# A change to a kernel

A Trainium2 kernel in raw Bass. Each change is traced through the code before it is run; then its result is given, and at the end why.

## The inputs

From the reference program:

~~~python
D_MODEL = 1024
BATCH = 1
SEQ = 256
DEPTH = 2
HEAD_DIM = 64
N_HEADS_A = D_MODEL // (2 * HEAD_DIM)
N_HEADS_B = D_MODEL // (2 * HEAD_DIM)
N_HEADS_C = D_MODEL // (2 * HEAD_DIM)
A_WIDTH = N_HEADS_A * HEAD_DIM
B_WIDTH = N_HEADS_B * HEAD_DIM
HYB_IN = 3 * A_WIDTH + 3 * B_WIDTH + N_HEADS_B
DIFF_QK = 2 * N_HEADS_C * HEAD_DIM
DIFF_V = N_HEADS_C * 2 * HEAD_DIM
D_FF = 2816
CONV_WIDTH = 3
ROPE_THETA = 10000.0
DILATED_PATTERNS = ((128, 1), (512, 4), (2048, 16))
BLOCK_Q = 128
NORM_EPS = 1e-6
SUBLN_EPS = 1e-5
N_EVEN = (DEPTH + 1) // 2
N_ODD = DEPTH // 2
CHUNK = 64
Q_BLOCK = 128
EPS = 1e-6
A_HEADS = 8
A_NOPE = 64
A_ROPE = 32
A_VDIM = 64
A_QLORA = 256
A_KVLORA = 128
B_HEADS = 4
B_DIM = 64
POOL_WINDOWS = (2, 4, 8, 16)
POOL_CH = 64
A_WIDTH_2 = A_HEADS * A_VDIM
B_WIDTH_2 = B_HEADS * B_DIM
C_WIDTH = len(POOL_WINDOWS) * POOL_CH
D_MIX = A_WIDTH_2 + B_WIDTH_2 + C_WIDTH
A_IN = A_QLORA + A_KVLORA + A_ROPE
B_IN = 3 * B_WIDTH_2
D_IN = A_IN + B_IN + C_WIDTH
def setup_inputs(seed=0):
    out = dict(first_inputs(seed))
    for name, value in second_inputs(seed + 1).items():
        if name != "x":
            out[name + "_2"] = value
    return out
def setup_inputs(seed=0):
    import zlib
    import numpy as np
    out = dict(_drawn_inputs(seed))
    spreads = {}
    factors = {'q_norm_g_2': 5.3,
     'kv_norm_g_2': 3.049,
     'final_g_2': 21.821,
     'pool_scale_2': 2.824,
     'b_group_2': 15.222}
    for name, (base, spread) in spreads.items():
        noise = np.random.default_rng([zlib.crc32(name.encode()), seed]).standard_normal(out[name].shape)
        drawn = base * np.exp(spread * noise) if base else spread * noise
        out[name] = __import__('jax').numpy.asarray(drawn.astype(out[name].dtype))
    for name, factor in factors.items():
        out[name] = (out[name] * factor).astype(out[name].dtype)
    return out
~~~

## The kernel

This version passes the check below. Parts that the changes do not touch are left out, as marked.

~~~python
import math
import numpy as np
import concourse.bass as bass
from concourse import mybir
from contextlib import ExitStack
F32 = mybir.dt.float32
F32R = mybir.dt.float32r
ALU = mybir.AluOpType
ACT = mybir.ActivationFunctionType
AX = mybir.AxisListType
P = 128
S = 256
NT = S // P
D = 1024
KT = D // P
HD = 64
DFF = 2816
FT = DFF // P
# ... lines 19 to 21 left out
EG = NE // NG
DE = 256
LAYERS = 2
CH = 2048
RING = 3
AHEAD = 2
# ... lines 28 to 35 left out
C_HYB = 1
C_HYB_OUT = C_HYB + 12
C_FFN = [C_HYB_OUT + 4, 0]
C_DIFF = C_FFN[0] + 3 * NFB
C_DIFF_OUT = C_DIFF + 12
C_FFN[1] = C_DIFF_OUT + 4
# ... lines 42 to 47 left out
S_LAYER = [C_LAYER[0], C_LAYER[0] + C_MOE]
# ... lines 49 to 51 left out
CAP = 64
NPAIR = NE // 2
# ... lines 54 to 82 left out
    at, out = 0, {}
# ... lines 84 to 87 left out
SMALL, SMALL_N = _columns([
# ... lines 89 to 99 left out
T_TILES = [8, 8, 8, 8, 8, 8] + [8, 3, 8, 8] * LAYERS
T_BASE = [sum(T_TILES[:q]) for q in range(len(T_TILES) + 1)]
# ... lines 102 to 106 left out
T_L0, T_L0O, T_F0, T_L1, T_L1O, T_F1 = range(6)
def t_layer(l, j):
    return 6 + 4 * l + j
def build(nc, x, stream, router, small, const, fgain, out):
    es = ExitStack()
    with es:
        def sb(name, shape, dt=F32):
            return es.enter_context(nc.sbuf_tensor(name, shape, dt))
        def sem(name):
            return es.enter_context(nc.semaphore(name))
        ring_at = -(-nc.sbuf_base // 32) * 32
        raw = sb("raw", [P, RING, CH])
        wh = sb("w_high", [P, RING, CH], F32R)
        wl = sb("w_low", [P, RING, CH], F32R)
        h = sb("residual", [P, NT, D])
        tok_at = -(-nc.sbuf_base // 32) * 32
        tok = sb("tok", [P, NT, D])
        xh_at = -(-nc.sbuf_base // 32) * 32
        xh = sb("x_high", [P, KT, S], F32R)
        xl = sb("x_low", [P, KT, S], F32R)
# ... lines 127 to 133 stand in the diff
        v_at = -(-nc.sbuf_base // 32) * 32
        v = sb("v", [P, NT, D])
        qk_tok_at = -(-nc.sbuf_base // 32) * 32
        qk_tok = sb("qk_tok", [P, NT, 512])
        rope_a_at = -(-nc.sbuf_base // 32) * 32
        rope_a = sb("rope_a", [P, NT, 512])
        rope_b_at = -(-nc.sbuf_base // 32) * 32
        rope_b = sb("rope_b", [P, NT, 512])
        c_tok_at = -(-nc.sbuf_base // 32) * 32
# ... lines 143 to 147 left out
        sm_at = -(-nc.sbuf_base // 32) * 32
        sm = sb("scores_masked", [P, 2, 384])
        probs_at = -(-nc.sbuf_base // 32) * 32
        probs = sb("probs", [P, 4, 384])
        pr, prT = probs[:, 0:2, :], probs[:, 2:4, :]
# ... lines 153 to 158 stand in the diff
        gh = sb("hid_high", [P, 2, 2, S], F32R)
        gl = sb("hid_low", [P, 2, 2, S], F32R)
        sml = sb("small_sb", [P, SMALL_N])
        con = sb("const_sb", [P, CONST_N])
        fg_at = -(-nc.sbuf_base // 32) * 32
        fg = sb("final_gain", [P, D])
        ssq = sb("ssq", [P, NT, 2])
        rstd = sb("rstd", [P, NT])
# ... lines 167 to 192 left out
        def over(name, shape, dt, at):
            return nc.alloc_sbuf_tensor_at(name, shape, dt, offset=at)
        half_at = [[(ring_at if i < 9 else ch_at - 9 * 4 * CH) + (2 * i + half) * 2 * CH for half in range(2)] for i in range(12)]
        half_at += [[tok_at, tok_at + 2 * CH], [probs_at + 4 * CH, qk_tok_at], [fg_at, rope_a_at]]
        half_at += [[rope_b_at, probs_at + 2 * CH], [xh_at + 4 * CH, xh_at + 6 * CH]]
        slot = [[over(f"expert_part{i}_{half}", [P, CH // 2], F32, half_at[i][half]) for half in range(2)]
# ... lines 199 to 204 stand in the diff
        pos, share_over = kept[:, 0:NT * LANES], kept[:, NT * LANES:]
        xg = [over(f"slots_x{i}", [P, KT, 4 * CAP], F32, xh_at + i * 4 * KT * 4 * CAP) for i in range(2)]
        pick = over("pick", [P, 2, NT, 4 * CAP], F32R, probs_at)
        spread = over("spread", [P, 3, NT, P], F32R, sm_at)
        ys_high = over("result_high", [P, D], F32R, rope_b_at)
        ys_low = over("result_low", [P, D], F32R, probs_at + 2 * CH)
        hidT = over("hid_turned", [P, 2, P], F32, c_tok_at)
        turner = over("turner", [P, NT, P + 2 * NE], F32R, c_tok_at + 4 * 2 * P)
        m_gate = over("expert_gate", [P, DE], F32, sT_at + 8 * DE)
        m_hidden = over("expert_hid", [P, DE], F32, sT_at + 12 * DE)
# ... lines 215 to 221 left out
        B = [es.enter_context(nc.psum_tensor(f"bank{i}", [P, 512], F32)) for i in range(8)]
        x_in = [sem(f"x_in{t}") for t in range(NT)]
        head_in, const_in, small_in, fg_in, out_done = map(sem, (
            "const_head_in", "const_in", "small_in", "fg_in", "out_done"))
        gain_in, gained_ready = map(sem, ("gain_columns_in", "gained_ready"))
        half_in = [[sem(f"chunk_in{i}_{part}") for part in range(2)] for i in range(RING)]
        w_high, w_low, chunk_used = map(sem, ("w_high_ready", "w_low_ready", "chunk_used"))
        ssq_ready, rstd_ready, tok_ready = map(sem, ("ssq_ready", "rstd_ready", "tok_ready"))
        pool_step = sem("pool_step")
        t_done, t_high, t_low = map(sem, ("t_done", "t_high_ready", "t_low_ready"))
        h_ready, bank_done = sem("h_ready"), sem("bank_done")
        dve_step, act_step = sem("dve_step"), sem("act_step")
        qk_tok_ready, qk_tr, qkT_ready, v_ready = map(sem, ("qk_tok_ready", "qk_transposed", "qkT_ready", "v_ready"))
        rows_done, fmask_ready = sem("forget_rows_done"), sem("forget_mask_ready")
        f_z, f_neg, f_ln, negc_ready = map(sem, ("forget_z_ready", "forget_neg_ready", "forget_ln_ready", "neg_c_ready"))
# ... lines 237 to 242 stand in the diff
            "expert_silu_ready", "expert_hid_ready", "expert_hid_transposed", "expert_hid_turned"))
        zero_ready = sem("zero_ready")
        slot_in = [[sem(f"expert_part_in{i}_{half}") for half in range(2)] for i in range(SLOTS)]
        part_used = sem("expert_part_used")
        lanes_ready, place_done, pick_ready, turner_ready, spread_done, spread_ready, comb_ready, route_ready = map(sem, (
            "lanes_ready", "places_done", "pick_ready", "turner_ready", "spread_done", "spread_ready", "combine_ready",
            "route_ready"))
        tok_high_ready, tok_low_ready, gx_done, x_even, x_odd = map(sem, (
            "tok_high_ready", "tok_low_ready", "slots_gathered", "slots_even_ready", "slots_odd_ready"))
        ys_half_done, ys_high_ready, ys_ready, sc_done = map(sem, (
            "result_half_done", "result_high_ready", "result_ready", "scatter_done"))
        over_turn = [sem(f"overflow_turn{l}") for l in range(LAYERS)]
        over_in = [sem(f"overflow_chunk_in{l}") for l in range(LAYERS)]
        c_ssq_ready, c_rstd_ready, c_tok_ready, mla_group, mla_q_copied = map(sem, (
            "c_ssq_ready", "c_rstd_ready", "c_tok_ready", "mla_group_done", "mla_q_copied"))
        z_done, na_ready, nexp_ready, ln_ready, sp_ready, cum_done, d_ready, a_ready, spv_done = map(sem, (
            "stick_z_done", "stick_na_ready", "stick_exp_ready", "stick_ln_ready", "stick_sp_ready", "stick_cum_done",
            "stick_d_ready", "stick_a_ready", "stick_pv_done"))
        pool_d, pool_dT, pool_y = map(sem, ("pool_d_done", "pool_dT_ready", "pool_y_done"))
        router_in, router_high, router_low = map(sem, ("router_in", "router_high_ready", "router_low_ready"))
        r_products, r_bias = sem("router_products_done"), sem("router_bias_done")
        r_sub, r_exp, r_dif, r_exp2 = map(sem, (
# ... lines 265 to 269 left out
        def ps(name, a=0, b=None):
            lo, hi = SMALL[name]
            return sml[:, lo + a:hi if b is None else lo + b]
        ident = cs("ident")
        @block.sync
        def _(sync):
# ... lines 276 to 282 left out
            for c in range(1, RING):
                for part in range(2):
                    cols = slice(part * CH // 2, (part + 1) * CH // 2)
                    sync.dma_start(raw[:, c, cols], stream[c][:, cols]).then_inc(half_in[c][part], 16)
# ... lines 287 to 290 left out
            def load(c):
# ... lines 292 to 295 left out
                for part in range(2):
                    cols = slice(part * n, part * n + n)
                    sync.wait_ge(w_low, 2 * c - 2 * RING + part + 1)
                    sync.dma_start(raw[:, u, cols], stream[split_source(c)][:, cols]).then_inc(half_in[u][part], 16)
            def load_part(l, i):
# ... lines 301 to 303 left out
                elif at == ONCE_SLOTS_X:
                    sync.wait_ge(chunk_used, S_LAYER[l] + C_MOE)
# ... lines 306 to 315 left out
                else:
# ... lines 317 to 320 left out
                    else:
                        sync.wait_ge(chunk_used, final + 1)
# ... lines 323 to 326 left out
            for l in range(LAYERS):
                last = S_LAYER[l] + C_MOE - 1
# ... lines 329 to 338 left out
        def _(pool):
# ... lines 340 to 346 left out
            def rms(by_half=False, final=False, latent=False):
                order = HALVES[by_half]
                norm[0] += 1
                for t in range(NT):
                    pool.wait_ge(ssq_ready, 4 * norm[0] - 3 + order.index((t, 1)))
                    link(nc.gpsimd.tensor_scalar(msq[:, t:t + 1], ssq[:, t, 0:1], ssq[:, t, 1:2], EPS, ALU.add, ALU.add))
                    nc.gpsimd.tensor_tensor(rstd[:, t:t + 1], msq[:, t:t + 1], cs("minus_half", 0, 1), ALU.pow)\
                        .then_inc(rstd_ready, 1)
                    if final:
                        link(nc.gpsimd.tensor_scalar(eps_msq[:, t:t + 1], msq[:, t:t + 1], EPS, 0.0, ALU.mult, ALU.add))
                    if latent:
                        latent_eps(t, msq[:, t:t + 1])
# ... lines 359 to 374 left out
            for j in range(8):
                pool.wait_ge(hss_ready, j + 1)
                cols = slice(2 * j, 2 * j + 2)
# ... lines 378 to 402 left out
        def _(act):
# ... lines 404 to 409 left out
            def split(c, off=0):
                u = c % RING
                if S_LAYER[1] <= c < S_LAYER[1] + RING:
                    act.wait_ge(part_used, last_part(RING + u) + 1)
                if c >= RING or not isinstance(off, int):
                    act.wait_ge(chunk_used, off * RING + (c - RING + 1))
                n = WIDTH.get(c, CH) // 2
                for half in range(2):
                    cols = slice(half * n, half * n + n)
                    act.wait_ge(half_in[u][half], (off + c // RING) * 16 + 16)
                    nc.scalar.activation(wh[:, u, cols], raw[:, u, cols], ACT.Copy).then_inc(w_high, 1)
            def rms(additions, by_half=False, pieces=range(4)):
                for i, (t, half) in enumerate(HALVES[by_half]):
                    if i not in pieces:
                        continue
                    if additions:
                        act.wait_ge(h_ready, 4 * (additions - 1) + i + 1)
                    elif half == 0:
                        act.wait_ge(x_in[t], 16)
                    cols = slice(half * 512, half * 512 + 512)
                    nc.scalar.activation(tok[:, t, cols], h[:, t, cols], ACT.Square, scale=float(D) ** -0.5,
                                         accum_out=ssq[:, t, half:half + 1]).then_inc(ssq_ready, 1)
            def squares_of_gained():
                for i, (t, half) in enumerate(HALVES[False]):
                    act.wait_ge(gained_ready, i + 1)
                    cols = slice(half * 512, half * 512 + 512)
                    nc.scalar.activation(tok[:, t, cols], v[:, t, cols], ACT.Square, scale=float(D) ** -0.5,
                                         accum_out=gained_ssq[:, t, half:half + 1]).then_inc(ssq_ready, 1)
            def high(q, dst, gain, free, tiles=None):
                act.wait_ge(chunk_used, free) if free else None
                for k in tiles or range(T_TILES[q]):
                    b, at = t_place(k)
                    act.wait_ge(t_done, T_BANK_BASE[q] + b + 1)
                    if at:
                        act.wait_ge(t_low, T_BASE[q] + k - 1)
                    nc.scalar.activation(dst[:, k, :], B[4 + b][:, at * S:at * S + S], ACT.Copy, scale=gain(k)).then_inc(t_high, 1)
# ... lines 446 to 453 left out
            def copy_v(c, banks, at, factor=None, norm=None):
                act.wait_ge(chunk_used, c + 1)
                if factor is not None:
                    act.wait_ge(rstd_ready, 2 * norm + 2)
# ... lines 458 to 460 left out
            def softmaxes(first, heads, between=None):
                for a in heads:
# ... lines 463 to 465 left out
                    for t, lo, hi in ((0, 0, 128), (1, 128, 384)):
                        ins = nc.scalar.activation(pr[:, a % 2, lo:hi], sm[:, a % 2, lo:hi], ACT.Exp,
                                                   bias=nmax[:, a, t:t + 1], scale=-1.0,
# ... lines 469 to 481 left out
            def projections(c0, qk_first, first, factor=None, norm=None):
                for g in range(6):
# ... lines 484 to 490 left out
                    split(c + 1 + AHEAD)
                    if g >= 4:
                        copy_v(c + 1, 2 * (g % 2), 512 * (g - 4), factor, norm)
            def plain(c0, n):
                for c in range(c0, c0 + n):
                    split(c + AHEAD)
            def glu(l):
# ... lines 498 to 509 stand in the diff
                    act.wait_ge(conv_ready, fi * 2 + 2)
                    nc.scalar.activation(gate[:, u, :], conv[:, u, :], ACT.Silu).then_inc(silu_ready, 1)
                def high_part(fi, u, buf, free):
                    act.wait_ge(hid_ready, fi + 1)
                    if free is not None:
                        act.wait_ge(chunk_used, free)
                    nc.scalar.activation(gh[:, buf, u, :], hid[:, u, :], ACT.Copy).then_inc(g_high, 1)
                f0 = l * FT
                plain(c0, 1)
                tile(0, f0, 0, c0, 0, c0 + 1 + AHEAD)
# ... lines 520 to 522 left out
                with act.Fori(0, (NFB - 1) // 2) as i:
                    for j in range(2):
                        c = c0 + 2 + 3 * j
                        for u in range(2):
                            fi = i * 4 + (f0 + 2 + 2 * j + u)
# ... lines 528 to 595 left out
            high(T_L0, xh, lambda k: ps("attn_g", k, k + 1), 0)
            split(1)
            split(AHEAD)
            act.wait_ge(chunk_used, C_FB + 1)
            nc.scalar.activation(f_w[0], B[2][0:8, 0:S], ACT.Identity,
                                 bias=sml[0:8, SMALL["b_f"][0]:SMALL["b_f"][1]]).then_inc(f_z, 1)
            act.wait_ge(f_neg, 1)
            link(nc.scalar.activation(f_w[2], f_w[1], ACT.Exp))
            nc.scalar.activation(f_w[3], f_w[2], ACT.Ln, bias=1.0).then_inc(f_ln, 1)
            projections(C_HYB, 0, 0)
# ... lines 606 to 613 stand in the diff
                rms(additions, False, (0, 1, 2))
                high(q, xh, gain, free, range(0, 4))
                rms(additions, False, (3,))
                high(q, xh, gain, free, range(4, 8))
            raw_high(T_L1, 2, lambda k: ps("attn_g", KT + k, KT + k + 1), C_DIFF - 1)
            act.wait_ge(lam_sum, 1)
            nc.scalar.activation(lamb[:, 2:4], lamb[:, 0:2], ACT.Exp).then_inc(lam_exp, 1)
            projections(C_DIFF, 4, 16, rstd, 2)
            softmaxes(16, range(2, 16), head_squares)
# ... lines 623 to 630 stand in the diff
                c0 = S_LAYER[l]
                factor, norm = ((both_rstd, 5), (rstd, 7))[l]
                if l == 0:
                    raw_high(t_layer(0, 0), 4, lambda k: both_gain[:, k:k + 1], c0 - 1)
# ... lines 635 to 637 left out
                else:
                    high(t_layer(l, 0), xh, lambda k: ps("norm1_g", l * KT + k, l * KT + k + 1), c0)
                    rms(5 + 2 * l)
                    plain(c0, 2)
                act.wait_ge(chunk_used, c0 + 2)
# ... lines 643 to 657 left out
                def mla_plain(i, at, with_v):
                    first = MLA_BANKS[i % 2]
                    act.wait_ge(*((mla_group, 2 * l + i // 2 + 1) if i % 2 == 0 else (chunk_used, c0 + C_UQ + i // 2 + 1)))
# ... lines 661 to 697 left out
                gain = lambda k: ps("norm2_g", l * KT + k, l * KT + k + 1)
# ... lines 699 to 703 left out
                act.wait_ge(rstd_ready, 2 * (6 + 2 * l) + 2)
                for t in range(NT):
                    nc.scalar.activation(tok_high[:, t, :], h[:, t, :], ACT.Copy, scale=rstd[:, t:t + 1]).then_inc(tok_high_ready, 1)
# ... lines 707 to 711 left out
        def _(dve):
            step = [0]
            tt, ts, stt = nc.vector.tensor_tensor, nc.vector.tensor_scalar, nc.vector.scalar_tensor_tensor
# ... lines 715 to 718 left out
            def split(c, off=0, halves=range(2)):
                u = c % RING
                if S_LAYER[1] <= c < S_LAYER[1] + RING:
                    dve.wait_ge(part_used, last_part(2 * RING + u) + 1)
                n = WIDTH.get(c, CH) // 2
                for half in halves:
                    cols = slice(half * n, half * n + n)
                    dve.wait_ge(w_high, off * (2 * RING) + (2 * c + half + 1))
                    tt(wl[:, u, cols], raw[:, u, cols], wh[:, u, cols].bitcast(F32), ALU.subtract).then_inc(w_low, 1)
# ... lines 728 to 730 left out
            def normed(n):
                dve.wait_ge(rstd_ready, 2 * n + 1)
                ts(tok[:, 0, :], h[:, 0, :], rstd[:, 0:1], None, ALU.mult).then_inc(tok_ready, 1)
                dve.wait_ge(rstd_ready, 2 * n + 2)
                for half in range(2):
                    cols = slice(half * 512, half * 512 + 512)
                    ts(tok[:, 1, cols], h[:, 1, cols], rstd[:, 1:2], None, ALU.mult).then_inc(tok_ready, 1)
            def low(q, dst, hi, gain, tiles=None):
                for k in tiles or range(T_TILES[q]):
                    b, at = t_place(k)
                    dve.wait_ge(t_high, T_BASE[q] + k + 1)
                    stt(dst[:, k, :], B[4 + b][:, at * S:at * S + S], gain(k), hi[:, k, :].bitcast(F32),
                        ALU.mult, ALU.subtract).then_inc(t_low, 1)
            def one(k):
                return cs("ones", 0, 1)
            def rope(n, c, banks, cos, sin, norm=None):
# ... lines 747 to 751 left out
                if norm is not None:
                    dve.wait_ge(rstd_ready, 2 * norm + 2)
                for t in range(NT):
# ... lines 755 to 764 left out
                    tt(qk_tok[:, t, :], rope_a[:, t, :], rope_b[:, t, :], ALU.add).then_inc(qk_tok_ready, 1)
            def scaled(n, c, banks, parts, factor=None):
                dve.wait_ge(chunk_used, c + 1)
# ... lines 768 to 775 left out
            def attention(first, n, masks, scale, dv, diff, between=None, score_bank=0, turned_bank=6):
# ... lines 777 to 815 left out
                def rest():
                    probs(0)
                    for a in range(n):
# ... lines 819 to 823 left out
                        if between is not None:
                            between(a)
                    dve.wait_ge(o_done, first + n)
                return start, rest
            def head_norms(a):
                if a % 2 and a >= 3:
                    j = (a - 3) // 2
                    dve.wait_ge(hrs_ready, j + 1)
                    for t in range(NT):
                        o = tok[:, t, j * P:(j + 1) * P]
                        ins = ts(o, o, hrs[:, 2 * j + t:2 * j + t + 1], None, ALU.mult)
# ... lines 835 to 848 stand in the diff
                for half in range(2):
# ... lines 850 to 870 stand in the diff
                    dve.wait_ge(g_high, fi + 1)
                    tt(gl[:, buf, u, :], hid[:, u, :], gh[:, buf, u, :].bitcast(F32), ALU.subtract).then_inc(g_low, 1)
# ... lines 873 to 894 stand in the diff
                A3 = lambda j, n: rw[:, j, 0:NT * n].rearrange("p (t e) -> p t e", t=NT)
                col = lambda j: rw[:, j, 0:NT]
                wide = lambda j, n: col(j).unsqueeze(2).broadcast_to([P, NT, n])
# ... lines 898 to 900 left out
                each = lambda j, n: group(j).unsqueeze(2).broadcast_to([P, NT * NG, n])
# ... lines 902 to 914 left out
                dve.wait_ge(rstd_ready, 2 * (6 + 2 * l) + 2)
# ... lines 916 to 948 left out
                nc.vector.tensor_reduce(col(12), A3(11, NG), AX.X, ALU.add).then_inc(r_dif, 1)
# ... lines 950 to 966 left out
            def picks(g):
                for t in range(NT):
                    lo = t * LANES + 4 * g
                    tt(pick[:, g % 2, t, :].rearrange("p (e j) -> p e j", e=4),
                       cs("slot", 1, CAP + 1).unsqueeze(1).broadcast_to([P, 4, CAP]),
                       pos[:, lo:lo + 4].unsqueeze(2).broadcast_to([P, 4, CAP]), ALU.is_equal).then_inc(pick_ready, 1)
            def moe(l):
                p0, q0 = l * NPAIR, l * NQUAD
                def slots_odd(g, j, bank):
                    dve.wait_ge(gx_done, 4 * (l * NG + g) + j + 1)
                    gain = ps("norm2_g", l * KT + 2 * j, l * KT + 2 * j + 2).unsqueeze(2).broadcast_to([P, 2, 4 * CAP])
# ... lines 978 to 987 left out
                def add():
                    for half in range(2):
                        dve.wait_ge(sc_done, 2 * (q0 + NQUAD) - 1 + half)
                        for t in range(NT):
                            cols = slice(half * 512, half * 512 + 512)
# ... lines 993 to 1006 left out
                for p in range(NPAIR):
# ... lines 1008 to 1015 left out
                    for half in range(2 * (p % 2)):
                        dve.wait_ge(ys_high_ready, 2 * (q0 + q) + half + 1)
                        cols = slice(half * 512, (half + 1) * 512)
# ... lines 1019 to 1024 left out
                with dve.If(overflow):
# ... lines 1026 to 1033 left out
                    for half in range(2):
                        for t in range(NT):
                            cols = slice(half * 512, half * 512 + 512)
# ... lines 1037 to 1039 left out
                nc.vector.engine_nop().then_inc(h_ready, 4)
            def gained(n, ready):
                dve.wait_ge(fg_in, 16 * ready)
                for t in range(NT):
                    dve.wait_ge(rstd_ready, 2 * n + t + 1)
                    stt(h[:, t, :], h[:, t, :], rstd[:, t:t + 1], fg[:, :], ALU.mult, ALU.mult).then_inc(h_ready, 2)
# ... lines 1046 to 1060 left out
            ts(gain_sub[:, :], ps("subln"), 1.0 - LAM_INIT, None, ALU.mult).then_inc(lam_sum, 1)
# ... lines 1062 to 1066 left out
            stt(f_w[1], f_w[0], -1.0, f_w[0], ALU.mult, ALU.min).then_inc(f_neg, 1)
# ... lines 1068 to 1074 left out
            def forget_masks(first):
                for i in range(first, first + 4):
# ... lines 1077 to 1080 left out
                    tt(forget_mask[i][:, P:384], rows, cs("causal", P, 384), ALU.add).then_inc(fmask_ready, 1)
# ... lines 1082 to 1098 left out
                rope(n, c, banks, *(("cos_q", "sin_q"), ("cos_k", "sin_k"))[g % 2], 2)
            start, rest = attention(0, 16, lambda a: cs("dilated") if a < 8 else forget_mask[a - 8], 1.0, HD, False)
            projections(C_HYB, 0, kinds0, start, forget_masks)
            dve.wait_ge(fmask_ready, 8)
# ... lines 1103 to 1111 stand in the diff
            dve.wait_ge(gain_in, 16)
            tt(both_gain[:, :], both_gain[:, :], ps("norm1_g", 0, KT), ALU.mult)
            dve.wait_ge(lam_exp, 1)
            link(tt(lamb[:, 5:6], lamb[:, 3:4], lamb[:, 2:3], ALU.subtract))
            link(ts(lamb[:, 6:7], lamb[:, 5:6], -LAM_INIT, None, ALU.add))
            start, rest = attention(16, 16, lambda a: cs("causal"), 1.0, P, True, head_norms)
            projections(C_DIFF, 4, kinds1, start)
# ... lines 1119 to 1127 stand in the diff
                for half in range(2):
                    cols = slice(half * 512, half * 512 + 512)
                    tt(v[:, t, cols], h[:, t, cols], fg[:, cols], ALU.mult).then_inc(gained_ready, 1)
            for l in range(LAYERS):
                c0 = S_LAYER[l]
                n = 8 + 5 * l
                factor = (both_rstd, rstd)[l]
                if l == 0:
                    raw_low(t_layer(0, 0), c0 - 1, lambda k: both_gain[:, k:k + 1])
                    dve.wait_ge(h_ready, 16)
# ... lines 1138 to 1141 left out
                    dve.wait_ge(rstd_ready, 10)
                    for t in range(NT):
                        dve.wait_ge(gained_ready, 2 * t + 2)
                        ts(h[:, t, :], v[:, t, :], rstd[:, t:t + 1], None, ALU.mult).then_inc(h_ready, 2)
                    plain(c0 + 1, 3)
                else:
                    gain = lambda k: ps("norm1_g", l * KT + k, l * KT + k + 1)
# ... lines 1149 to 1153 left out
                dve.wait_ge(rstd_ready, 2 * (5, 7)[l] + 2)
                dve.wait_ge(c_rstd_ready, l + 1)
                for t in range(NT):
# ... lines 1157 to 1163 left out
                    tt(kr_tok[:, t, :], rope_a[:, t, 0:32], rope_b[:, t, 0:32], ALU.add).then_inc(c_tok_ready, 1)
                scaled(n, c0 + 3, 2, [(0, 256, HD ** -0.5), (256, 512, 1.0)], factor)
                low(t_layer(l, 1), cl, ch, lambda k: ps("c_g", l * 3 + k, l * 3 + k + 1))
                def stick_masked(first):
                    for i in range(first, first + 2):
                        dve.wait_ge(z_done, 4 * l + i + 1)
                        link(tt(zm[:, i, :], B[4 + i % 2][:, 0:384], cs("strict"), ALU.add))
                        stt(sw[:, i, :], zm[:, i, :], -1.0, zm[:, i, :], ALU.mult, ALU.min).then_inc(na_ready, 1)
# ... lines 1172 to 1201 left out
                for i in range(4):
                    dve.wait_ge(ln_ready, 4 * l + i + 1)
                    stt(sw[:, i, :], zm[:, i, :], 0.0, sw[:, i, :], ALU.max, ALU.add).then_inc(sp_ready, 1)
# ... lines 1205 to 1224 left out
                gain = lambda k: ps("norm2_g", l * KT + k, l * KT + k + 1)
# ... lines 1226 to 1230 left out
        def _(pe):
            mm = nc.tensor.matmul
            def product(o, ah, al, bh, bl, start, stop, **kw):
                mm(o, ah, bh, start=start, stop=False, **kw)
                mm(o, ah, bl, start=False, stop=False, **kw)
                return mm(o, al, bh, start=False, stop=stop, **kw)
            def low_half(c, half, off=0):
                pe.wait_ge(w_low, off * (2 * RING) + (2 * c + half + 1))
# ... lines 1239 to 1268 left out
            def normed_transposes(q):
                n = toks[0]
                toks[0] += 3
                pe.wait_ge(tok_ready, n + 1)
                for t in range(NT):
                    for b in range(4):
                        if t and b % 2 == 0:
                            pe.wait_ge(tok_ready, n + 2 + b // 2)
                        first = 4 * (b // 2) + b % 2
                        for k in (first, first + 2):
                            at = t_place(k)[1] * S + t * P
                            ins = nc.tensor.transpose(B[4 + b][:, at:at + P], tok[:, t, k * P:(k + 1) * P], ident)
                        if t:
                            ins.then_inc(t_done, 1)
            def raw_transposes(q, additions, t, half, by_half=False):
                pe.wait_ge(h_ready, 4 * (additions - 1) + HALVES[by_half].index((t, half)) + 1)
                for b in (2 * half, 2 * half + 1):
                    first = 4 * half + b % 2
                    for k in (first, first + 2):
                        at = t_place(k)[1] * S + t * P
                        ins = nc.tensor.transpose(B[4 + b][:, at:at + P], h[:, t, k * P:(k + 1) * P], ident)
                    if t:
                        ins.then_inc(t_done, 1)
# ... lines 1292 to 1342 left out
            def attention(first, n, operands, v_of, dv, between=None, score_bank=0, turned_bank=6):
# ... lines 1344 to 1358 left out
                def values(a):
# ... lines 1360 to 1366 left out
                    mm(z[:, dv:2 * dv], pt[:, 2 * P:3 * P], v_of(a, 1), start=False, stop=True).then_inc(pv_done, 1)
# ... lines 1368 to 1381 left out
            def out_projection(c0, q, behind_first=None):
                for half in range(2):
                    run(group(c0 + 2 * half, 2, [B[2 * half][:, :], B[2 * half + 1][:, :]], 512, None if half else q,
                              bank_done, behind_first if half else None))
            def down(c, off, buf, last, first=False, turns=None):
                u = c % RING
                for t in range(NT):
                    for half in range(2):
                        for k in range(2):
# ... lines 1391 to 1393 left out
                            ins = product(B[2 * half + t][:, :], gh[:, buf, k, t * P:(t + 1) * P],
                                          gl[:, buf, k, t * P:(t + 1) * P], wh[:, u, lo:lo + 512], wl[:, u, lo:lo + 512],
                                          first and k == 0, last and k == 1, skip_group_check=True)
                            if last and t and half and k == 0:
                                raw_transposes(*turns, 1, 0)
                        if last and not (t and half):
                            ins.then_inc(bank_done, 1)
                        if last and t and not half:
                            raw_transposes(*turns, 0, 0)
                ins.then_inc(chunk_used, 1)
# ... lines 1404 to 1422 stand in the diff
                    for u in range(2):
# ... lines 1424 to 1430 stand in the diff
                with pe.Fori(1, (NFB - 1) // 2) as i:
                    for j in range(2):
                        turn(i, j)
                pe.wait_ge(g_low, f0 + FT)
                down(c0 + 3 * NFB - 1, 0, 0, True, False, ((T_L1, 2), (t_layer(0, 0), 4))[l])
            def moe(l):
# ... lines 1437 to 1468 left out
                def up(p):
                    n = 4 * (l * NG + p // 4 + 1)
                    pe.wait_ge(x_even, n // 2)
                    pe.wait_ge(x_odd, n // 2)
                    if p0 + p:
                        pe.wait_ge(m_turned, p0 + p)
                    for j in range(4):
                        i = PARTS * p + j
                        w = slot[slot_of(i)]
                        arrived(i, 0)
                        arrived(i, 1)
                        for kk in range(2):
                            k = 2 * j + kk
                            for half in range(2):
                                x_of = slice((p // 2 % 2 * 2 + half) * CAP, (p // 2 % 2 * 2 + half + 1) * CAP)
                                ins = mm(B[0][half * CAP:(half + 1) * CAP, :], xg[p // 4 % 2][:, k, x_of],
                                         w[half][:, kk * 512:(kk + 1) * 512],
                                         start=k == 0, stop=k == KT - 1)
                        ins.then_inc(part_used, 1)
# ... lines 1488 to 1492 left out
                def down(p):
# ... lines 1494 to 1500 left out
                    last = p == NPAIR - 1
# ... lines 1502 to 1515 left out
                def scatter(q, half):
                    pe.wait_ge(ys_ready, 2 * (q0 + q) + half + 1)
                    cols = slice(half * 512, (half + 1) * 512)
# ... lines 1519 to 1523 left out
                def clear_sums():
                    for half in range(4):
                        for j in range(4):
                            mm(B[4 + half][:, j * P:(j + 1) * P], zero[:, :], zero[:, :], start=True, stop=False,
                               skip_group_check=True)
# ... lines 1529 to 1535 left out
                mm(total, cs("ones"), chosen[1], start=False, stop=True, skip_group_check=True).then_inc(place_done, 1)
# ... lines 1537 to 1602 left out
            normed_transposes(T_L0)
            low_half(C_FB, 1)
            narrow(wh[:, C_FB, :], wl[:, C_FB, :], 8, B[2], T_L0).then_inc(chunk_used, 1)
            def head_rows(a):
                r = (a % 2) * HD
                return qT[r:r + HD, a // 2, :], kT[r:r + HD, a // 2, :]
            start, rest = attention(0, 16, head_rows, lambda a, t: v[:, t, a * HD:(a + 1) * HD], HD)
            projections(C_HYB, 0, None, start, forget_rows)
            pe.wait_ge(v_ready, 4)
# ... lines 1612 to 1627 stand in the diff
                n = 8 + 5 * l
                vr = 8 + 6 * l
                additions = (4, 7)[l]
                if l:
                    for t in range(NT):
                        raw_transposes(t_layer(l, 0), additions, t, 0)
                run(group(c0, 2, [B[0][:, 0:G0W], B[1][:, 0:G0W]], G0W, t_layer(l, 0), None,
                          lambda: second_half(t_layer(l, 0), additions)))
# ... lines 1636 to 1642 left out
                def stick_scores(first):
                    for i in range(first, first + 2):
# ... lines 1645 to 1650 left out
                        mm(b[:, S:384], k[:, P:S], q[:, P:S], start=True, stop=True).then_inc(z_done, 1)
# ... lines 1652 to 1661 left out
                def latent_q(g):
# ... lines 1663 to 1671 left out
                    ins.then_inc(chunk_used if g else mla_group, 1)
                def latent_kv(g):
# ... lines 1674 to 1680 left out
                    ins.then_inc(chunk_used if g else mla_group, 1)
# ... lines 1682 to 1695 left out
                def other_mixers(a):
                    if a == 0:
                        pe.wait_ge(qkT_ready, 2 * (n + 5))
                        for g in range(4):
                            o = B[6 + g // 2][0:HD, (g % 2) * S:(g % 2 + 1) * S]
                            col = 768 + g * HD
                            mm(o, v[:, 0, col:col + HD], cs("pool", g * 384, g * 384 + S), start=True, stop=False,
                               skip_group_check=True)
# ... lines 1704 to 1734 left out
                additions = 6 + 2 * l
                def first_half():
                    for t in range(NT):
                        raw_transposes(t_layer(l, 3), additions, t, 0, True)
                out_projection(c0 + C_OUT2, t_layer(l, 2), first_half)
                n = NG + NE
                bias = sml[0:n, SMALL["router_b"][0] + l:SMALL["router_b"][0] + l + 1].broadcast_to([n, P])
# ... lines 1742 to 1745 left out
                for k in range(KT):
                    pe.wait_ge(t_low, T_BASE[t_layer(l, 3)] + k + 1)
                    both = router_w[:, :, k * n:(k + 1) * n]
                    for t in range(NT):
                        lo = 2 * t * n
                        mm(B[0][:, lo:lo + 2 * n], router_xh[:, k, t * P:(t + 1) * P], both, start=k == 0 and t == 0, stop=False,
                           skip_group_check=True)
                        ins = mm(B[0][:, lo:lo + n], router_xl[:, k, t * P:(t + 1) * P], both[:, 0, :], start=False, stop=k == KT - 1,
                                 skip_group_check=True)
# ... lines 1755 to 1768 left out
        lo, hi = CONST[name]
# ... lines 1770 to 1814 left out
def _stream(a):
# ... lines 1816 to 1822 left out
        for lo, hi in groups:
# ... lines 1824 to 1838 left out
    for l in range(LAYERS):
        up, down = a["ffn_w_up"][l], a["ffn_w_down"][l]
# ... lines 1841 to 1845 left out
        c0 = C_LAYER[l]
# ... lines 1847 to 1850 left out
        for e in range(NE):
            gate, up, down = (a[k][l, e // EG, e % EG] for k in ("w_gate_2", "w_up_2", "w_down_2"))
# ... lines 1853 to 1864 left out
        lo, hi = SMALL[name]
# ... lines 1866 to 1899 left out
~~~

## The check

Each version is built for the chip and then run in the instruction-level simulator with its race detector on. The run must end, and the outputs must be finite and agree with the reference within bounds. A version can fail by a data race, a semaphore race, a deadlock, NaN or inf, wrong values, a read of memory that it has not written, or a refusal by the build. The simulator fills memory that was never written with NaN and refuses most reads of bytes that still belong to an earlier tile. The race detector takes semaphore waits and drains, with what follows from them, as order. Queue order serves between TensorE's matmuls and transposes, except in the row-tile case below; on another engine it does not order a compute instruction's write after an earlier compute instruction's read, whatever the distance. It also counts as data races, when nothing orders them, two engines on one PSUM bank and 32-partition quadrant, reads included; two matmuls from different row tiles of one tiling mode into one bank and quadrant; and two Pool instructions in which different Q7 cores both read or both write the same 16 partitions, the cores being counted from each operand's start partition. A wait on an engine's compute instruction covers its earlier compute instructions. Most reads of SBUF or PSUM bytes last written under another tensor's name are refused, padding included.

## Change 1, to the kernel above

~~~diff
--- before.py
+++ after.py
@@ -127,7 +127,9 @@
         ch_at = -(-nc.sbuf_base // 32) * 32
         ch = sb("c_high", [P, 3, S], F32R)
         cl = sb("c_low", [P, 3, S], F32R)
+        qT_at = -(-nc.sbuf_base // 32) * 32
         qT = sb("qT", [P, 8, S])
+        kT_at = -(-nc.sbuf_base // 32) * 32
         kT = sb("kT", [P, 8, S])
         sT_at = -(-nc.sbuf_base // 32) * 32
         sT = sb("stick_qkT", [P, 4, S])
@@ -153,6 +155,7 @@
         zm, sw = sb("stick_z", [P, 4, 384]), probs
         mla_tok = (qk_tok[:, :, 0:384], c_tok)
         conv, gate = rope_a[:, :, 0:S], rope_a[:, :, S:2 * S]
+        rstd_row, gate_in = v[:, 0, 0:S], v[:, 1, 0:2 * S].rearrange("p (u s) -> p u s", u=2)
         hid = rope_b[:, :, 0:S]
         dT = rope_b[0:HD, :, :].rearrange("p t d -> p (t d)").rearrange("p (g s) -> p g s", g=4)
         gh_at = -(-nc.sbuf_base // 32) * 32
@@ -199,6 +202,7 @@
                 for i in range(SLOTS)]
         over_chunk = [over(f"overflow_chunk{j}", [P, CH], F32, half_at[RING + j][0]) for j in range(3)]
         router_xh, router_xl = (over(f"router_x_{n}", [P, KT, S], F32R, at) for n, at in (("high", v_at), ("low", gh_at)))
+        ffn_xh, ffn_xl = (over(f"ffn_x_{n}", [P, KT, S], F32R, at) for n, at in (("high", qT_at), ("low", kT_at)))
         tok_high = over("tok_high", [P, NT, D], F32R, v_at)
         tok_low = over("tok_low", [P, NT, D], F32R, gh_at)
         kept = over("routing_kept", [P, NT * (LANES + NE)], F32, c_tok_at + 4 * (2 * P + NT * (P + 2 * NE)))
@@ -237,6 +241,7 @@
         s_done, nm_ready, p_ready, p_tr, pT_ready, pv_done, o_done = map(sem, (
             "scores_done", "neg_max_ready", "probs_ready", "probs_transposed", "probsT_ready", "pv_done", "o_done"))
         hss_ready, hrs_ready, lam_sum, lam_exp = map(sem, ("head_ssq_ready", "head_rstd_ready", "lam_sum", "lam_exp"))
+        row_done, row_ready, gate_ready = map(sem, ("rstd_row_done", "rstd_row_ready", "gate_ready"))
         conv_init, conv_ready, silu_ready, hid_ready, g_high, g_low = map(sem, (
             "conv_init", "conv_ready", "silu_ready", "hid_ready", "hid_high_ready", "hid_low_ready"))
         m_silu, m_hid, m_tr, m_turned = map(sem, (
@@ -498,12 +503,12 @@
                 c0 = C_FFN[l]
                 nc_b, nc_w = SMALL["conv_b"][0] + l * FT, SMALL["conv_w"][0] + l * 3 * FT
                 def tile(f, fi, u, c, off, lookahead):
-                    act.wait_ge(chunk_used, off * RING + (c + 1))
+                    act.wait_ge(gate_ready, fi + 1)
                     if not isinstance(f, int) or f >= 2 or l:
                         act.wait_ge(hid_ready, fi - 1)
                     wcol = sml[:, bass.ds(f + (nc_w + 2 * FT), 1)]
                     bcol = sml[:, bass.ds(f + nc_b, 1)]
-                    nc.scalar.activation(conv[:, u, :], B[4 + u][:, 0:S], ACT.Identity, bias=bcol,
+                    nc.scalar.activation(conv[:, u, :], gate_in[:, u, :], ACT.Identity, bias=bcol,
                                          scale=wcol).then_inc(conv_init, 1)
                     if lookahead is not None:
                         split(lookahead, off)
@@ -606,8 +611,14 @@
             softmaxes(0, range(2, 16))
             high(T_L0O, xh, one, C_HYB_OUT)
             plain(C_HYB_OUT, 3)
-            rms(1, True)
-            high(T_F0, xh, lambda k: ps("ffn_g", k, k + 1), C_FFN[0])
+            def ffn_high(l):
+                gain = lambda k: ps("ffn_g", l * KT + k, l * KT + k + 1)
+                q = (T_F0, T_F1)[l]
+                rms(1 + 2 * l, True, (0, 1))
+                high(q, ffn_xh, gain, 0, range(0, 4))
+                rms(1 + 2 * l, True, (2, 3))
+                high(q, ffn_xh, gain, 0, range(4, 8))
+            ffn_high(0)
             split(C_FFN[0] - 1 + AHEAD)
             glu(0)
             def raw_high(q, additions, gain, free):
@@ -623,8 +634,7 @@
             head_squares(17)
             high(T_L1O, xh, lambda k: gain_sub[:, 0:1], C_DIFF_OUT)
             plain(C_DIFF_OUT, 3)
-            rms(3, True)
-            high(T_F1, xh, lambda k: ps("ffn_g", KT + k, KT + k + 1), C_FFN[1])
+            ffn_high(1)
             split(C_FFN[1] - 1 + AHEAD)
             glu(1)
             for l in range(LAYERS):
@@ -835,14 +845,17 @@
                     if j == 7:
                         ins.then_inc(tok_ready, 2)
             banks_read = [0]
-            def add_bank(t, half, c):
+            def add_bank(t, half, c, by_rstd=False):
                 if c is None:
                     banks_read[0] += 1
                     dve.wait_ge(bank_done, banks_read[0])
                 else:
                     dve.wait_ge(chunk_used, c + 1)
                 cols = slice(half * 512, half * 512 + 512)
-                tt(h[:, t, cols], h[:, t, cols], B[2 * half + t][:, :], ALU.add).then_inc(h_ready, 1)
+                if by_rstd:
+                    stt(h[:, t, cols], B[2 * half + t][:, :], rstd[:, t:t + 1], h[:, t, cols], ALU.mult, ALU.add).then_inc(h_ready, 1)
+                else:
+                    tt(h[:, t, cols], h[:, t, cols], B[2 * half + t][:, :], ALU.add).then_inc(h_ready, 1)
             def out_projection(c0, between=None):
                 split(c0 + AHEAD)
                 split(c0 + 1 + AHEAD)
@@ -850,21 +863,20 @@
                     add_bank(0, half, None)
                     add_bank(1, half, c0 + 2 * half + 1)
                     if half == 0:
-                        if between is None:
-                            split(c0 + 2 + AHEAD)
-                        else:
-                            between()
+                        between()
             def glu(l):
                 c0 = C_FFN[l]
                 cw = SMALL["conv_w"][0] + l * 3 * FT
-                def tile(f, fi, u, buf):
+                def tile(f, fi, u, buf, c, off):
+                    dve.wait_ge(chunk_used, off * RING + (c + 1))
+                    tt(gate_in[:, u, :], B[4 + u][:, 0:S], rstd_row, ALU.mult).then_inc(gate_ready, 1)
                     w0 = sml[:, bass.ds(f + cw, 1)]
                     w1 = sml[:, bass.ds(f + (cw + FT), 1)]
                     dve.wait_ge(conv_init, fi + 1)
-                    stt(conv[:, u, 1:S], B[4 + u][:, 0:S - 1], w1, conv[:, u, 1:S], ALU.mult, ALU.add)\
+                    stt(conv[:, u, 1:S], gate_in[:, u, 0:S - 1], w1, conv[:, u, 1:S], ALU.mult, ALU.add)\
                         .then_inc(conv_ready, 1)
                     dve.wait_ge(conv_ready, fi * 2 + 1)
-                    stt(conv[:, u, 2:S], B[4 + u][:, 0:S - 2], w0, conv[:, u, 2:S], ALU.mult, ALU.add)\
+                    stt(conv[:, u, 2:S], gate_in[:, u, 0:S - 2], w0, conv[:, u, 2:S], ALU.mult, ALU.add)\
                         .then_inc(conv_ready, 1)
                     dve.wait_ge(silu_ready, fi + 1)
                     tt(hid[:, u, :], gate[:, u, :], B[4 + u][:, S:2 * S], ALU.mult).then_inc(hid_ready, 1)
@@ -873,22 +885,26 @@
                 f0 = l * FT
                 plain(c0, 1)
                 split(c0 + 1 + AHEAD)
-                tile(0, f0, 0, 0)
-                tile(1, f0 + 1, 1, 0)
+                dve.wait_ge(row_done, l + 1)
+                nc.vector.tensor_copy(rstd_row, B[6][:, 0:S]).then_inc(row_ready, 1)
+                dve.wait_ge(row_ready, l + 1)
+                tile(0, f0, 0, 0, c0, 0)
+                tile(1, f0 + 1, 1, 0, c0 + 1, 0)
                 with dve.Fori(0, (NFB - 1) // 2) as i:
                     for j in range(2):
                         c = c0 + 2 + 3 * j
                         split(c + AHEAD, i * 2)
                         split(c + 1 + AHEAD, i * 2)
                         for u in range(2):
-                            tile(i * 4 + (2 + 2 * j + u), i * 4 + (f0 + 2 + 2 * j + u), u, (1 + j) % 2)
+                            tile(i * 4 + (2 + 2 * j + u), i * 4 + (f0 + 2 + 2 * j + u), u, (1 + j) % 2, c + u, i * 2)
                         split(c + 2 + AHEAD, i * 2)
+                dve.wait_ge(rstd_ready, 4 * l + 4)
                 for t, half in ((0, 0), (0, 1), (1, 0)):
-                    add_bank(t, half, None)
+                    add_bank(t, half, None, True)
             def raw_low(q, last, gain):
                 split(last + AHEAD, 0, (0,))
                 low(q, xl, xh, gain, range(0, 4))
-                add_bank(1, 1, last)
+                add_bank(1, 1, last, True)
                 split(last + AHEAD, 0, (1,))
                 low(q, xl, xh, gain, range(4, 8))
             def route(l):
@@ -1103,9 +1119,15 @@
             rest()
             nc.vector.engine_nop().then_inc(tok_ready, 2)
             low(T_L0O, xl, xh, one)
-            out_projection(C_HYB_OUT)
-            normed(1)
-            low(T_F0, xl, xh, lambda k: ps("ffn_g", k, k + 1))
+            def ffn_low(l, c0):
+                gain = lambda k: ps("ffn_g", l * KT + k, l * KT + k + 1)
+                q = (T_F0, T_F1)[l]
+                def between():
+                    split(c0 + 2 + AHEAD)
+                    low(q, ffn_xl, ffn_xh, gain, range(0, 4))
+                out_projection(c0, between)
+                low(q, ffn_xl, ffn_xh, gain, range(4, 8))
+            ffn_low(0, C_HYB_OUT)
             split(C_FFN[0] - 1 + AHEAD)
             glu(0)
             raw_low(T_L1, C_DIFF - 1, lambda k: ps("attn_g", KT + k, KT + k + 1))
@@ -1119,9 +1141,7 @@
             rest()
             head_norms(17)
             low(T_L1O, xl, xh, lambda k: gain_sub[:, 0:1])
-            out_projection(C_DIFF_OUT)
-            normed(3)
-            low(T_F1, xl, xh, lambda k: ps("ffn_g", KT + k, KT + k + 1))
+            ffn_low(1, C_DIFF_OUT)
             split(C_FFN[1] - 1 + AHEAD)
             glu(1)
             def gained_parts(t):
@@ -1404,19 +1424,39 @@
             def glu(l):
                 c0 = C_FFN[l]
                 f0 = l * FT
-                def up(fi, u, c, off, q=None):
-                    if u is not None and (not isinstance(off, int) or c >= c0 + 2):
+                def up_product(u, s, g, k, start):
+                    lo = k * 2 * P + g * P
+                    return product(B[4 + u][:, g * S:(g + 1) * S], wh[:, s, lo:lo + P], wl[:, s, lo:lo + P],
+                                   ffn_xh[:, k, :], ffn_xl[:, k, :], start, k == KT - 1, skip_group_check=True)
+                def first_up(c, q, additions):
+                    s = c % RING
+                    low_half(c, 0)
+                    for k in range(KT // 2):
+                        pe.wait_ge(t_low, T_BASE[q] + max(k, 2) + 1)
+                        up_product(0, s, 0, k, k == 0)
+                    raw_transposes(q, additions, 1, 1, True)
+                    for k in range(KT // 2):
+                        up_product(0, s, 1, k, False)
+                    low_half(c, 1)
+                    for k in range(KT // 2, KT):
+                        pe.wait_ge(t_low, T_BASE[q] + k + 1)
+                        up_product(0, s, 0, k, False)
+                    pe.wait_ge(rstd_ready, 4 * l + 4)
+                    for t in range(NT):
+                        ins = mm(B[6][:, t * P:(t + 1) * P], rstd[:, t:t + 1].broadcast_to([P, P]), ident, start=True, stop=True)
+                    ins.then_inc(row_done, 1)
+                    for k in range(KT // 2, KT):
+                        ins = up_product(0, s, 1, k, False)
+                    ins.then_inc(chunk_used, 1)
+                def up(fi, u, c, off):
+                    if not isinstance(off, int) or c >= c0 + 2:
                         pe.wait_ge(hid_ready, fi - 1)
                     s = c % RING
                     for g in range(2):
                         for k in range(KT):
                             if g == 0 and k % (KT // 2) == 0:
                                 low_half(c, k // (KT // 2), off)
-                            lo = k * 2 * P + g * P
-                            if q is not None and g == 0:
-                                pe.wait_ge(t_low, T_BASE[q] + max(k, 2) + 1)
-                            ins = product(B[4 + u][:, g * S:(g + 1) * S], wh[:, s, lo:lo + P], wl[:, s, lo:lo + P],
-                                          xh[:, k, :], xl[:, k, :], k == 0, k == KT - 1)
+                            ins = up_product(u, s, g, k, k == 0)
                     ins.then_inc(chunk_used, 1)
                 def turn(i, j):
                     c = c0 + 2 + 3 * j
@@ -1424,7 +1464,7 @@
                         up(i * 4 + (f0 + 2 + 2 * j + u), u, c + u, i * 2)
                     pe.wait_ge(g_low, i * 4 + (f0 + 2 * j + 2))
                     down(c + 2, i * 2, j, False, isinstance(i, int) and j == 0)
-                up(f0, 0, c0, 0, (T_F0, T_F1)[l])
+                first_up(c0, (T_F0, T_F1)[l], 1 + 2 * l)
                 up(f0 + 1, 1, c0 + 1, 0)
                 for j in range(2):
                     turn(0, j)
@@ -1612,16 +1652,20 @@
             rest()
             pe.wait_ge(const_in, 16)
             transposes(T_L0O, tok, tokens_ready())
-            out_projection(C_HYB_OUT, T_L0O)
-            normed_transposes(T_F0)
+            def ffn_turned(q, c0, first, additions):
+                def first_half():
+                    for t in range(NT):
+                        raw_transposes(q, additions, t, 0, True)
+                out_projection(c0, first, first_half)
+                raw_transposes(q, additions, 0, 1, True)
+            ffn_turned(T_F0, C_HYB_OUT, T_L0O, 1)
             glu(0)
             start, rest = attention(16, 16, head_rows, lambda a, t: v[:, t, (a // 2) * P:(a // 2 + 1) * P], P)
             projections(C_DIFF, 4, T_L1, start, None, lambda: second_half(T_L1, 2))
             pe.wait_ge(v_ready, 8)
             rest()
             transposes(T_L1O, tok, tokens_ready())
-            out_projection(C_DIFF_OUT, T_L1O)
-            normed_transposes(T_F1)
+            ffn_turned(T_F1, C_DIFF_OUT, T_L1O, 3)
             glu(1)
             for l in range(LAYERS):
                 c0 = S_LAYER[l]
~~~

### Trace

1. Hunks in order.
- qT_at and kT_at are recorded before `qT` and `kT`.
- `rstd_row` (v[:,0,0:256]) and `gate_in` (v[:,1,0:512]) become views of `v`.
- `ffn_xh` and `ffn_xl` are laid over qT and kT, 8 KiB per partition each.
- New semaphores: row_done, row_ready, gate_ready.
- ACT glu tile: waits gate_ready instead of chunk_used, and reads gate_in instead of B[4+u].
- ACT: `ffn_high` replaces rms plus high for both FFNs.
- DVE: add_bank gains a by_rstd form; out_projection always calls `between()`.
- DVE glu tile: waits chunk_used, writes gate_in, reads gate_in in the convolution. Glu copies rstd_row from B[6] and adds with rstd.
- DVE: `ffn_low` replaces normed plus low.
- PE: `first_up` on B[4] with a row matmul into B[6]; `up` reads ffn_xh and ffn_xl; `ffn_turned` replaces out_projection plus normed_transposes.

2. Overlays. Is qT still being read when ACT writes ffn_xh with free = 0? `high` waits t_done, which PE raises in raw transposes issued after the attention matmuls that read qT. A wait on an engine's compute instruction covers its earlier compute instructions. DVE writes ffn_xl behind t_high. The sizes match: 8 x 256 x 4 bytes. Both operands are written under their own names before PE reads them, since PE waits t_low. Whether an expert load could land on these bytes depends on left-out lines of load_part.

3. First FFN transposes, l = 0, additions = 1. DVE adds (0,0) and (1,0), so h_ready = 2. PE then runs the half-0 transposes into B[4] and B[5] inside the second group, and t_done rises twice. ACT runs rms pieces 0 and 1, then high for k = 0..3. For k = 2, `act.wait_ge(t_low, T_BASE[q] + k - 1)` waits for the low of k = 0 on the same bank, so ACT and DVE do not meet there. DVE's `between` first does split(17): C_HYB_OUT = 13, so 13 + 2 + 2 = 17. ACT supplied it beforehand with `plain(C_HYB_OUT, 3)`, which is chunks 15, 16, 17. No cycle here.

4. first_up, c = 17. Its first product waits for T_BASE + 3, so k = 0 and k = 2 have left B[4] before it is overwritten. After the four products of g = 0, `raw_transposes(q, additions, 1, 1, True)` needs h_ready = 4, which follows DVE's add of (1,1) on chunk_used = 17 from the output projection. B[6] and B[7] then feed high and low for k = 4..7.
Does g = 1 accumulate on stale data, as its first matmul has start False? The PSUM page of the Trainium skill says that first_mm clears the bits of the whole bank in the written quadrants. The g = 0, k = 0 start therefore leaves columns 256:512 clear, and g = 1 overwrites first.

5. Row matmul. PE waits t_low through k = 7, so B[6] is free. It waits rstd_ready = 4l + 4: two norms of two increments give 4 for l = 0, and four norms give 8 for l = 1. The product of broadcast rstd and ident puts rstd[n] in column n on every partition. The value is right, and DVE's copy waits row_done.

6. Scaling algebra: gate is multiplied by rstd_row before the convolution; the up half stays raw, and its factor per token is applied after the down product in add_bank by_rstd. That is consistent, as the SiLU sees normalised values. Pool writes the next rstd column only after ssq_ready, which follows h_ready for that token tile, hence after DVE's reads.

7. Now the glu start, where ACT's dependency moved from PE to DVE. C_FFN[0] = 13 + 4 = 17. ACT's splits before glu(0) reach `split(C_FFN[0] - 1 + AHEAD)`, chunk 18. In glu, `plain(c0, 1)` splits chunk 19. Next is `tile(0, f0, 0, c0, 0, c0 + 1 + AHEAD)`, with lookahead = 17 + 1 + 2 = 20. Inside the tile the order is `act.wait_ge(gate_ready, fi + 1)`, the activation into conv, and only then `split(lookahead, off)`. So chunk 20's w_high increments lie behind gate_ready ≥ 1.

8. DVE's order in glu(0): `plain(c0, 1)`, `split(c0 + 1 + AHEAD)`, `dve.wait_ge(row_done, l + 1)`, the copy, the row_ready wait, `tile(0, f0, 0, 0, c0, 0)`. The second is split(20), whose half 0 waits `w_high` ≥ 2·20 + 0 + 1 = 41. ACT has split chunks 0..19, two increments each, so w_high = 40. The 41st increment is the first half of ACT's split(20). DVE raises gate_ready only inside its tile, after split(20).

9. Is there another source for either semaphore? w_high is raised only in ACT's `split` among printed lines, in chunk order, and split(20) is the tile's lookahead. The gate_ready increment appears only at `tt(gate_in[:, u, :], ..., rstd_row, ALU.mult).then_inc(gate_ready, 1)`. The body of DVE's `plain` is left out; however many chunks it covers, the explicit split(20) stands before the tile. The old code had no such cycle: ACT waited on chunk_used, which PE raised without chunk 20, and reached its split(20) without DVE.

10. Can PE break it? PE finishes first_up(17), raises row_done and chunk_used = 18, does up on chunk 18, and continues until it needs hid_ready or a later w_low. None of that raises w_high or gate_ready. ACT sits at gate_ready 0 < 1 and DVE at w_high 40 < 41, both for ever.

11. Remaining places, briefly. In the loop gate_in is rewritten by DVE after its own reads, with conv_ready then silu_ready waited in the previous tile of that u, and ACT's read is covered by conv_init. tok_ready loses three increments per FFN on DVE, and PE drops the matching normed_transposes. No earlier fault shows in the printed lines.

12. Forecast: the cycle between ACT's gate_ready wait and DVE's wait for chunk 20's w_high is met on every schedule, at the first tile of the first FFN. Nothing before it in the printed code fails. The run should stop as a deadlock.

Verdict before the run: it deadlocks (chance of passing: 3 in 100).

### Result

The version deadlocked.

~~~text
DeadlockException: Deadlock detected!
simulate(): machine quiescent with 13 timeline(s) still parked — deadlock:
  Core 0: DVE waits for ACT, ACT waits for DVE.
  The program has branches, so an instruction said to be still to come may never run.
  Core 0: DVE is stuck at I-3921 (TensorTensor, kernel.py:737): w_high_ready (Sem115) is 40 and must be >= 41. ACT I-1879 (Activation, kernel.py:425) would add 1, but comes 2 instructions after I-1876, where ACT is stuck; 109 more instructions would add to it.
  Core 0: ACT is stuck at I-1876 (Activation, kernel.py:511): gate_ready (Sem152) is 0 and must be >= 1. DVE I-3928 (TensorTensor, kernel.py:872) would add 1, but comes 4 instructions after I-3921, where DVE is
~~~

## Trying a fix

Steps 7 to 9 found this: DVE's w_high_ready at 40 needing 41 is split(20), and ACT's gate_ready at 0 needing 1 stands before its own split(20). Splitting the lookahead before the gate wait cuts the cycle in every tile, the loop's likely twin included.

~~~diff
--- before.py
+++ after.py
@@ -504,4 +504,6 @@
                 nc_b, nc_w = SMALL["conv_b"][0] + l * FT, SMALL["conv_w"][0] + l * 3 * FT
                 def tile(f, fi, u, c, off, lookahead):
+                    if lookahead is not None:
+                        split(lookahead, off)
                     act.wait_ge(gate_ready, fi + 1)
                     if not isinstance(f, int) or f >= 2 or l:
@@ -511,6 +513,4 @@
                     nc.scalar.activation(conv[:, u, :], gate_in[:, u, :], ACT.Identity, bias=bcol,
                                          scale=wcol).then_inc(conv_init, 1)
-                    if lookahead is not None:
-                        split(lookahead, off)
                     act.wait_ge(conv_ready, fi * 2 + 2)
                     nc.scalar.activation(gate[:, u, :], conv[:, u, :], ACT.Silu).then_inc(silu_ready, 1)
~~~

ACT's split(20) needs chunk_used 18, which PE raises at the end of first_up without DVE's tile, and the load of chunk 20, which needs only chunk 17's low halves. DVE then passes 41 and raises gate_ready. In the loop the lookahead arguments are left out; they likely ask for no more than the tile's former chunk_used wait. A race or wrong value behind the deadlock remains possible, since nothing past this point has run. Chance of passing: 80 in 100.

The patched version passed the check.

The run confirms that moving the lookahead breaks the cycle at the first tile and that both FFNs then run through the loop, whose lookahead arguments the try guessed at. It was not run on a chip. The patch cures the fault, since the order on ACT's queue itself changes. It gives up starting the convolution's activation before the lookahead split; all of the change stays.

## Why change 1 failed

The deciding rule comes from the code: two in-order queues deadlock when each waits for an increment that stands behind the other's wait. Before the change the same DVE split also stood before the tile, but ACT waited there on `chunk_used`, which PE raises without chunk 20, so ACT reached its lookahead without DVE. The debugging page of the Trainium skill lists unsatisfiable semaphore waits as a cause of hangs, so a chip would hang too.

The trace in hindsight. Steps 7 and 8 decided it, and they hold: each gives one side of the cycle. Step 10 rightly showed that PE cannot break it. Step 2 left open whether an expert load reaches the qT and kT bytes, because lines of `load_part` are left out. Step 9 noted that the body of DVE's `plain` is left out, which did not matter, since the explicit split stands before the tile. The patched version keeps the overlay, the bank order and the scaling, so its pass settles those doubts for the check. No second fault showed.

To carry over. When a new step on one engine is put between a producer and a consumer on two others, and the consumer's wait is redirected to that step, list what stands before the step on its own queue, lookahead splits included, and check that none of it waits for work behind the redirected wait.
